# A change to a kernel

A Trainium2 kernel in raw Bass. Each change is traced through the code before it is run; then its result is given, and at the end why.

## The inputs

From the reference program:

~~~python
D_MODEL = 1024
BATCH = 1
SEQ = 256
DEPTH = 1
MIX_WIDTH = D_MODEL
N_MLSTM_HEADS = 4
MLSTM_HEAD_DIM = 128
MLSTM_WIDTH = N_MLSTM_HEADS * MLSTM_HEAD_DIM
N_SB_HEADS = 8
SB_HEAD_DIM = 64
SB_WIDTH = N_SB_HEADS * SB_HEAD_DIM
CONV_WIDTH = 4
MLSTM_CHUNK = 128
SB_BLOCK = 128
PROJ_WIDTH = 4 * MLSTM_WIDTH + 2 * N_MLSTM_HEADS + 3 * SB_WIDTH
PROJ_SPLITS = (2 * MLSTM_WIDTH, 3 * MLSTM_WIDTH, 4 * MLSTM_WIDTH,
               4 * MLSTM_WIDTH + N_MLSTM_HEADS, 4 * MLSTM_WIDTH + 2 * N_MLSTM_HEADS)
MEM_TOKENS = 256
N_XATTN_HEADS = 4
XATTN_HEAD_DIM = D_MODEL // N_XATTN_HEADS
PEER_HEADS = 8
PEER_N_KEYS = 128
PEER_N_EXPERTS = PEER_N_KEYS * PEER_N_KEYS
PEER_TOPK = 16
PEER_QUERY_DIM = 256
PEER_HALF = PEER_QUERY_DIM // 2
PEER_CHUNK = 128
EPS = 1e-6
DEPTH_2 = 2
N_META = 16
D_CONV = 512
CONV_A_WIDTH = 3
DN_HEADS = 4
DN_HEAD_DIM = 128
DN_DIM = DN_HEADS * DN_HEAD_DIM
DN_CONV_WIDTH = 4
DN_CHUNK = 64
D_MIX = D_CONV + DN_DIM
SWA_HEADS = 16
SWA_KV_HEADS = 4
def setup_inputs(seed=0):
    out = dict(first_inputs(seed))
    for name, value in second_inputs(seed + 1).items():
        if name != "x":
            out[name + "_2"] = value
    return out
def setup_inputs(seed=0):
    import zlib
    import numpy as np
    out = dict(_drawn_inputs(seed))
    spreads = {}
    factors = {'conv_b': 2.932,
     'igate_b': 64.0,
     'mlstm_norm_g': 3.519,
     'sb_norm_g': 3.438,
     'xattn_norm_g': 8.0,
     'mem_norm_g': 8.0,
     'ffn_norm_g': 7.608,
     'dn_norm_w_2': 3.315,
     'swa_q_norm_w_2': 8.0,
     'swa_k_norm_w_2': 8.0,
     'swa_sinks_2': 8.0}
    for name, (base, spread) in spreads.items():
        noise = np.random.default_rng([zlib.crc32(name.encode()), seed]).standard_normal(out[name].shape)
        drawn = base * np.exp(spread * noise) if base else spread * noise
        out[name] = __import__('jax').numpy.asarray(drawn.astype(out[name].dtype))
    for name, factor in factors.items():
        out[name] = (out[name] * factor).astype(out[name].dtype)
    return out
~~~

## The kernel

This version passes the check below. Parts that the changes do not touch are left out, as marked.

~~~python
from contextlib import ExitStack
import numpy as np
import concourse.bass as bass
from concourse import mybir
F32 = mybir.dt.float32
F32R = mybir.dt.float32r
U32 = mybir.dt.uint32
ALU = mybir.AluOpType
ACT = mybir.ActivationFunctionType
AX = mybir.AxisListType
P = 128
T1 = 256
T2 = 272
D = 1024
NC = 8
EPS = 1e-6
# ... lines 17 to 19 left out
SLOTW = 2048
# ... lines 21 to 23 left out
VEC = [("mix_g", 8), ("xat_g", 8), ("mem_g", 8), ("ffn_g", 8), ("fin_g", 8), ("conv_w", 32), ("conv_b", 8),
# ... lines 25 to 31 left out
    at, out = 0, {}
# ... lines 33 to 36 left out
VCOL, NVEC = columns(VEC)
# ... lines 38 to 46 left out
PLACE = {key: n for n, key in enumerate(ORDER)}
SHAPE = {name: (kc, f) for name, _, kc, f in STREAM}
N_PQ = PLACE[("pq", 0)]
N_L2 = PLACE[("w_in2", 0)]
N_ALL = len(ORDER)
STAGES = ["mix1", "xat", "peer", "fin", "mix2", "ffn0", "swa", "ffn1"]
# ... lines 53 to 60 left out
class Lane:
# ... lines 62 to 65 left out
    def stage(self, name):
        self.sem, self.name, self.n = self.sems[name], name, 0
    def up(self, *key):
        assert self.marks.get(key, (self.sem,))[0] is self.sem
        self.n += 1
        self.marks[key] = (self.sem, self.n)
        self.ends[self.name] = (self.sem, self.n)
        return self.sem, 1
    def at(self, *key):
        return self.marks[key] if self.final else self.marks.get(key, (self.sem, 0))
    def now(self):
        return self.sem, self.n
    def end(self, name):
        return self.ends.get(name, (self.sem, 0)) if self.final else (self.sem, 0)
    def wait_ge(self, sem, value):
        if value and self.passed.get(sem.name, 0) < value:
            self.passed[sem.name] = value
            self.e.wait_ge(sem, value)
def rounds(items, steps, depth, apart):
    live, todo, n, out = [], list(items), -1, []
# ... lines 86 to 91 left out
        out.append([(it, s) for it, s in live])
# ... lines 93 to 103 left out
def build(nc, d):
    top = ExitStack()
    with top:
        def sbuf(ctx, name, shape, dt=F32):
            return ctx.enter_context(nc.sbuf_tensor(name, shape, dt))
        def sem(name):
            return top.enter_context(nc.semaphore(name))
        T = Lane({s: sem(f"tensor_{s}") for s in STAGES})
        V = Lane({s: sem(f"vector_{s}") for s in STAGES})
        A = Lane({s: sem(f"scalar_{s}") for s in STAGES})
        G = Lane({s: sem(f"gpsimd_{s}") for s in STAGES})
        S = Lane({})
        con = sbuf(top, "con", [P, NCON])
        vec = sbuf(top, "vec", [P, NVEC])
        gates1 = sbuf(top, "gates1", [P, 8, 8])
        gates2 = sbuf(top, "gates2", [P, 8, 8])
        xT = sbuf(top, "xT", [P, NC, T2])
        XR = xT[:, :, 16:T2]
        sqT = sbuf(top, "sqT", [P, NC, T2])
        rsb = sbuf(top, "rsb", [P, T2])
# ... lines 124 to 131 stand in the diff
        mid = top.enter_context(ExitStack())
# ... lines 133 to 139 stand in the diff
            ks = sbuf(ph, "ks", [P, 4, T1])
            vs = sbuf(ph, "vs", [P, 2, 512])
            pre = sbuf(ph, "pre", [P, 2, 3 + T1])
            cacc = sbuf(ph, "cacc", [P, 2, T1])
# ... lines 144 to 151 stand in the diff
            oT = sbuf(ph, "oT", [P, 8, T1])
            eb = [sbuf(ph, f"eb{i}", [P, T1]) for i in range(8)]
            pT = [sbuf(ph, f"pT{i}", [P, 2, T1]) for i in range(4)]
            xst = sbuf(ph, "st", [P, 8, 4])
        mid.close()
# ... lines 157 to 162 stand in the diff
            htok = sbuf(ph, "htok", [P, 2, D])
            idx = sbuf(ph, "idx", [P, 2, P], U32)
# ... lines 165 to 177 stand in the diff
            best = sbuf(ph, "best", [P, 16])
            pos = sbuf(ph, "pos", [P, 16], U32)
            pij = sbuf(ph, "pij", [P, 2, 16], U32)
            pf = sbuf(ph, "pf", [P, 2, 16])
            eid = sbuf(ph, "eid", [P, 2, 16])
            sm = sbuf(ph, "sm", [P, 2])
# ... lines 184 to 190 stand in the diff
            qkv = sbuf(ph, "qkv", [P, 12, T2])
            pre2 = sbuf(ph, "pre2", [P, 2, 3 + T2])
# ... lines 193 to 232 left out
        s_meta, s_mem, s_sub, s_selb = sem("meta_loaded"), sem("mem_loaded"), sem("sub_loaded"), sem("selb_loaded")
# ... lines 234 to 236 left out
        s_w = [sem(f"v{i}_gathered") for i in range(NV_)]
        def C(name, lo=0, hi=None):
            at, n = CCOL[name]
            return con[:, at + lo:at + (n if hi is None else hi)]
        def vcol(name, i, np_=P):
            at, _ = VCOL[name]
            return vec[0:np_, at + i:at + i + 1]
        ident = C("ident")
        eps = C("eps")
# ... lines 246 to 249 left out
        def mm(out, pairs, start=True, stop=True):
            for k, pr in enumerate(pairs):
                ins = T.e.matmul(pr[2] if len(pr) > 2 else out, pr[0], pr[1], start=(start and k == 0),
                                 stop=(stop and k == len(pairs) - 1), skip_group_check=True)
            return ins
# ... lines 255 to 258 left out
        def act(out, in_, func, bias=0.0, scale=1.0, accum=None):
            if accum is None:
                return A.e.activation(out, in_, func, bias=bias, scale=scale)
            return A.e.activation(out, in_, func, bias=bias, scale=scale, accum_out=accum)
        def stt(out, a, s, b, op0, op1):
            return V.e.scalar_tensor_tensor(out=out, in0=a, scalar=s, in1=b, op0=op0, op1=op1)
        def ts(out, a, s1, op0, s2=None, op1=None):
            if op1 is None:
                return V.e.tensor_scalar(out, a, s1, None, op0)
            return V.e.tensor_scalar(out, a, s1, s2, op0, op1)
# ... lines 269 to 271 left out
        def loaded(n):
            return s_slab[n % NSLOT], 16 * (n // NSLOT + 1)
# ... lines 274 to 280 stand in the diff
            kc, f = SHAPE[name]
            return [wbuf(n)[:, q, 0:kc * f].rearrange("p (c f) -> p c f", c=kc) for q in range(2)]
        def split_scalar(n):
            w = slab(n)
            A.wait_ge(*loaded(n))
            if wuser(n) is not None:
                A.wait_ge(*T.at("slab", wuser(n)))
            copyA(wbuf(n)[:, 0, 0:w.shape[1]], w).then_inc(*A.up("whi", n))
        def split_vector(n):
            w, b = slab(n), wbuf(n)
            wd = w.shape[1]
            V.wait_ge(*A.at("whi", n))
            V.e.tensor_tensor(b[:, 1, 0:wd], w, b[:, 0, 0:wd].bitcast(F32), ALU.subtract).then_inc(*V.up("wlo", n))
        def split_tensor(n):
            T.wait_ge(*V.at("wlo", n))
        def ahead(n, split):
            if n < N_PQ:
                split(n + 1)
            elif n < N_L2:
                if n > N_PQ:
                    split(n)
            else:
                for m in ((n + 1, n + 2) if n == N_L2 else (n + 2,)):
                    if m < N_ALL:
                        split(m)
# ... lines 306 to 351 left out
        def gain_scalar(key, src, g, width, hi, c):
            act(hi[:, c, 0:width], src[:, c, 0:width], ACT.Copy, scale=vcol(g, c)).then_inc(*A.up(key, "hi", c))
        def square_scalar(key, src, width, c, sq=sqT):
            act(sq[:, c, 0:width], src[:, c, 0:width], ACT.Square).then_inc(*A.up(key, "sq", c))
        def root_scalar(key, width, bank, rs=rsb):
            A.wait_ge(*T.at(key, "sum"))
            act(rs[:, 0:width], bank[:, 0:width], ACT.Sqrt, bias=eps).then_inc(*A.up(key, "root"))
        def gain_vector(key, src, g, width, split, c):
            hi, lo = split
            V.wait_ge(*A.at(key, "hi", c))
            stt(lo[:, c, 0:width], src[:, c, 0:width], vcol(g, c), hi[:, c, 0:width].bitcast(F32),
                ALU.mult, ALU.subtract).then_inc(*V.up(key, "lo", c))
        def norm_of_vector(key, width, rs=rsb):
            V.wait_ge(*A.at(key, "root"))
            V.e.reciprocal(rs[:, 0:width], rs[:, 0:width]).then_inc(*V.up(key, "rs"))
            V.wait_ge(*V.now())
# ... lines 368 to 371 left out
        def squares_gpsimd(key, width, sq=sqT):
            G.wait_ge(*A.at(key, "sq", 0))
            for c in range(1, NC):
                G.wait_ge(*A.at(key, "sq", c))
                if c > 1:
                    G.wait_ge(*G.now())
                G.e.tensor_tensor(sq[:, 0, 0:width], sq[:, 0, 0:width], sq[:, c, 0:width], ALU.add).then_inc(*G.up(key, "acc"))
        def sum_tensor(key, width, bank, sq=sqT):
            T.wait_ge(*G.at(key, "acc"))
            mm(bank[:, 0:width], [(C("o1024"), sq[:, 0, 0:width])]).then_inc(*T.up(key, "sum"))
        def columns_tensor(key, blocks, bank, rs=rsb):
# ... lines 383 to 386 left out
        def scaled_vector(to, bank, key, width, rs=rsb, np_=P):
# ... lines 388 to 746 left out
        def mix1_scalar():
# ... lines 748 to 774 left out
            for i in (4, 5):
# ... lines 776 to 780 left out
                for j in range(2):
                    A.wait_ge(*T.at("pj", "w_in", i, j))
                    act(vtok[:, j, (i - 4) * 256:(i - 4) * 256 + 256], pbank("w_in", i, j)[:, 0:256], ACT.Copy,
                        scale=rcol[:, j:j + 1]).then_inc(*A.up("ev", "w_in", i, j))
# ... lines 785 to 792 left out
            for x in MIX:
# ... lines 794 to 799 left out
                if i > 11:
                    A.wait_ge(*T.at("pj", name, i, j))
                    act(vs[:, j, (i - 12) * 256:(i - 12) * 256 + 256], pbank(name, i, j)[:, 0:256], ACT.Copy,
                        scale=rcol[:, j:j + 1]).then_inc(*A.up("ev", name, i, j))
            A.wait_ge(*V.at("nm", "col"))
            for x in STK:
# ... lines 806 to 811 left out
                if i > 3:
                    A.wait_ge(*T.at("pj", name, i, j))
                    act(vtm[:, j, (i - 4) * 256:(i - 4) * 256 + 256], pbank(name, i, j)[:, 0:256], ACT.Copy,
                        scale=rcol[:, 2 + j:3 + j]).then_inc(*A.up("ev", name, i, j))
# ... lines 816 to 912 left out
        def stage_wait(q, name):
            for other in (T, V, A, G):
                q.wait_ge(*other.end(name))
# ... lines 916 to 941 left out
        def residual2_vector(c):
            gain_vector("np", XR, "ffn_g", T1, HP, c)
            ts(sqT[:, c, 0:T1], XR[:, c, :], vcol("ffn_g", c), ALU.mult).then_inc(*V.up("np", "xg"))
        def residual2_scalar(c):
            A.wait_ge(*V.at("ev", "wo", c // 2, c % 2))
            gain_scalar("np", XR, "ffn_g", T1, HP[0], c)
            square_scalar("np", XR, T1, c, HSQ)
        def xat_scalar():
            A.stage("xat")
# ... lines 951 to 957 stand in the diff
                    root_scalar("nx", T1, B[2])
# ... lines 959 to 964 left out
            for i in range(4):
                ahead(PLACE["wo", i], split_scalar)
# ... lines 967 to 971 left out
        def xat_gpsimd():
# ... lines 973 to 979 stand in the diff
            return [("choose", n, h, s) for s in range(19)]
        def peer_plan():
            out = scores_of(0) + [("tokens",)]
            out += [x for x in woven([[x] for x in choice_of(0, 0)], scores_of(1), 2)]
            todo = []
            for h in range(1, 7):
                todo += scores_of(h + 1) + choice_of(0, h)
            todo += choice_of(0, 7)
# ... lines 988 to 990 left out
            def pump(steps):
                for x in todo[:steps]:
                    out.append(x)
                    taken.add(x)
                del todo[:steps]
            for q in range(2 * P + LAG):
                if q < 2 * P:
                    n, e_ = divmod(q, P)
                    while ("choose", n, e_ // 16, 18) not in taken:
# ... lines 1000 to 1007 stand in the diff
        PEER = peer_plan()
        def cand_jobs(n, h):
            return [(sv_[:, q, :], si[:, q, :], sc[:, n, 2 * h + q, :], s2[:, q, 0:P]) for q in range(2)]
        def final_jobs():
            return [(best[:, :], pos[:, :], cand[:, :], s2[:, 0, :])]
        def before_choice(n, h):
            return (n, h - 1) if h else (n - 1, 7)
        def choose_vector(n, h, s):
            key = ("ch", n, h)
            pv, pi = pf[:, :, :], pij[:, :, :]
            if s in (0, 6):
                if s == 0:
                    V.wait_ge(*A.at("sc", n, h))
                else:
                    V.wait_ge(*V.at(*key, "cand"))
# ... lines 1023 to 1048 left out
                V.e.tensor_tensor(cand[:, :].rearrange("p (i j) -> p i j", i=16), a, b_, ALU.add).then_inc(*V.up(*key, "cand"))
# ... lines 1050 to 1055 left out
            elif s < 18:
                side, k = divmod(s - 12, 3)
                o3 = oneh[:, side, :].rearrange("p (k i) -> p k i", k=16)
                if k == 0:
                    V.wait_ge(*V.at(*key, "pf"))
                    V.e.tensor_tensor(o3, C("iota").unsqueeze(1).to_broadcast([P, 16, 16]),
                                      pf[:, side, :].unsqueeze(2).to_broadcast([P, 16, 16]), ALU.is_equal).then_inc(*V.up(*key, "hit", side))
                elif k == 1:
                    V.wait_ge(*V.at(*key, "hit", side))
                    V.e.tensor_tensor(o3, o3, sif[:, side, :].unsqueeze(1).to_broadcast([P, 16, 16]), ALU.mult).then_inc(*V.up(*key, "pick", side))
# ... lines 1066 to 1068 left out
            else:
                g = gat[:, n, h, :]
                V.wait_ge(*V.at(*key, "eid", 1))
                stt(eid[:, 0, :], eid[:, 0, :], 128.0, eid[:, 1, :], ALU.mult, ALU.add).then_inc(*V.up(*key, "expert"))
                V.wait_ge(*V.now())
                V.e.tensor_copy(idx[:, n, 16 * h:16 * h + 16], eid[:, 0, :]).then_inc(*V.up("idx", n, h))
                V.wait_ge(*A.at("gexp", n, h))
                V.e.reciprocal(sm[:, 1:2], sm[:, 0:1]).then_inc(*V.up(*key, "rsum"))
# ... lines 1077 to 1085 stand in the diff
                    if j == 0:
                        ahead(N_PQ + h, split_vector)
                    if j < 2:
                        V.wait_ge(*T.at("pj", "pq", h, j))
                        if h > 1:
                            V.wait_ge(*T.at("sc", h - 2))
                        scaled_vector(qpb[h % 2][:, j, :], pbank("pq", h, j)[:, 0:T1], "np", T1).then_inc(*V.up("ev", "pq", h, j))
# ... lines 1093 to 1096 left out
                elif x[0] == "u":
                    q = x[1]
                    n, e_ = divmod(q, P)
                    V.wait_ge(s_u[q % NU], 16 * (q // NU + 1))
# ... lines 1101 to 1127 stand in the diff
                if x[0] == "scores" and x[2] < 2:
                    if x[2] == 0:
                        ahead(N_PQ + x[1], split_scalar)
                elif x[0] == "scores":
                    h = x[1]
                    A.wait_ge(*T.at("sc", h))
                    for n in range(2):
                        copyA(sc[:, n, 2 * h:2 * h + 2, :].rearrange("p a b -> p (a b)"),
                              B[2 + h % 2][:, n * 256:n * 256 + 256]).then_inc(*A.up("sc", n, h))
                elif x[0] == "tokens":
                    A.wait_ge(*V.at("np", "col"))
                    for n in range(2):
                        for half in range(2):
                            A.wait_ge(*T.at("htok", n, half))
                            act(htok[:, n, half * 512:half * 512 + 512], B[4 + 2 * n + half][:, :], ACT.Copy,
                                scale=rcol[:, n:n + 1]).then_inc(*A.up("htok", n, half))
                elif x[0] == "choose" and x[3] == 10:
                    _, n, h, _ = x
                    g = gat[:, n, h, :]
                    A.wait_ge(*V.at("ch", n, h, "gap"))
# ... lines 1148 to 1162 stand in the diff
        def peer_gpsimd():
            stage_wait(G, "xat")
            G.stage("peer")
            for x in PEER:
                if x[0] in ("u", "v"):
                    q = x[1]
                    n, e_ = divmod(q, P)
# ... lines 1170 to 1176 stand in the diff
            T.stage("peer")
            def h_ready(c):
                T.wait_ge(*V.at("np", "lo", c))
            for x in PEER:
                if x[0] == "scores" and x[2] < 2:
                    proj("pq", x[1], x[2], HP, T1, h_ready)
                    if x[1:] == (0, 0):
                        stage_wait(T, "xat")
                        sum_tensor("np", T1, B[2], HSQ)
                elif x[0] == "scores":
                    h = x[1]
                    b = B[2 + h % 2]
                    T.wait_ge(s_sub, 16)
                    T.wait_ge(*V.at("ev", "pq", h, 1))
                    if h > 1:
                        T.wait_ge(*A.at("sc", 1, h - 2))
                        if h == 2:
                            T.wait_ge(*V.at("np", "col"))
                    elif h == 0:
                        T.wait_ge(*A.at("np", "root"))
                    for n in range(2):
# ... lines 1198 to 1203 stand in the diff
                    columns_tensor("np", TB, B[2])
                    for n in range(2):
                        for half in range(2):
                            for q in range(4):
                                ins = tr(B[4 + 2 * n + half][:, q * P:q * P + P], sqT[:, 4 * half + q, n * P:n * P + P], P)
                            ins.then_inc(*T.up("htok", n, half))
# ... lines 1210 to 1221 stand in the diff
                            if n:
                                T.wait_ge(*V.at("peer_x", 0, half))
                            else:
                                T.wait_ge(*V.at("ev", "pq", 7, half))
                            for r in range(4):
                                c = 4 * half + r
# ... lines 1228 to 1274 stand in the diff
            out = rounds([("unit", 0), ("unit", 1)], 9, 2, 1)
# ... lines 1276 to 1281 stand in the diff
                if todo:
                    live.append([todo.pop(0), 0])
                out.append([("chunk", ci, s) for ci, s in live])
# ... lines 1285 to 1287 left out
            out.append([("qe", 0, 0)])
# ... lines 1289 to 1296 left out
        LV = C("lvl").rearrange("p (l i) -> p l i", l=7)
# ... lines 1298 to 1300 left out
        def heads(bank, ln, n=None):
            n = n or ln
# ... lines 1303 to 1324 stand in the diff
            for x in MIX2:
                if x[0] == "pj":
                    proj(x[1], x[2], x[3], HH, T2, an_ready)
# ... lines 1328 to 1338 left out
        def delta_tensor(what, h, s):
            if what == "unit":
                q, sq = h, (bbt, kbe)[h]
# ... lines 1342 to 1404 left out
        def delta_scalar(what, h, s):
            if what == "unit":
                q, base, sq = h, (0, 4)[h], (bbt, kbe)[h]
# ... lines 1408 to 1431 left out
            def at(b, h):
                return b[0:ln, h * ln:h * ln + ln]
# ... lines 1434 to 1634 left out
        def side2_vector(i, j):
# ... lines 1636 to 1644 left out
            else:
# ... lines 1646 to 1652 left out
                elif part == 1:
# ... lines 1654 to 1656 left out
                    ts(cva[:, k, :], ain[:, k, 2:2 + T2], vcol("conv_a", 3 * c + 2), ALU.mult).then_inc(*V.up("ca0", c))
                    V.wait_ge(*V.now())
                    causal3_vector("ca", cva[:, k, :], ain[:, k, :], "conv_a", c)
                    V.e.tensor_tensor(cva[:, k, :], cva[:, k, :], rsb[:, :], ALU.mult).then_inc(*V.up("cas", c))
                else:
                    V.wait_ge(*V.at("cas", c))
                    V.wait_ge(*T.at("an0", "sum"))
                    V.e.tensor_tensor(sqT[:, c, :], b, cva[:, k, :], ALU.mult).then_inc(*V.up("ev", "w_in2", i, j))
                    V.marks["mix2", c] = V.now()
        def side2_scalar(i, j):
            if j == 0:
                ahead(N_L2 + i, split_scalar)
            if i < 6:
                z = sqT[:, 4 + 2 * (i - 4) + j, :]
                A.wait_ge(*V.at("ev", "w_in2", i, j))
                act(z, z, ACT.Silu).then_inc(*A.up("z", 2 * (i - 4) + j))
            elif i < 8:
                conv2_scalar(i, j)
# ... lines 1675 to 1682 stand in the diff
                V.e.memset(pre2[:, i, 0:3], 0.0).then_inc(*V.up("pad2", i))
            for j in range(2):
                conv2_vector(0, j)
            V.wait_ge(*T.at("gates2", 1))
            scaled_vector(be, B[6][0:4, 0:T2], "an0", T2, np_=4).then_inc(*V.up("be_raw"))
            scaled_vector(tmp2, B[7][0:4, 0:T2], "an0", T2, np_=4).then_inc(*V.up("dt_raw"))
            V.wait_ge(*V.now())
            ts(tmp2, tmp2, vcol("dtb", 0, 4), ALU.add).then_inc(*V.up("dtb"))
            V.wait_ge(*V.now())
            stt(gg, tmp2, -1.0, tmp2, ALU.mult, ALU.max).then_inc(*V.up("dabs"))
# ... lines 1693 to 1696 left out
            stt(sp_, tmp2, 0.0, gg, ALU.max, ALU.add).then_inc(*V.up("dsp"))
            V.wait_ge(*V.now())
            V.wait_ge(*A.at("alog"))
            ts(gg, sp_, ea4, ALU.mult, s2=-1.0, op1=ALU.mult).then_inc(*V.up("gg"))
            V.wait_ge(*V.now())
            for ci, (s, ln) in enumerate(CHUNKS):
                V.e.tensor_tensor_scan(bd[:, s:s + ln], C("one272")[0:4, 0:ln], gg[:, s:s + ln], 0.0, ALU.mult, ALU.add).then_inc(*V.up("decay", ci))
# ... lines 1704 to 1711 left out
            for x in MIX2:
                if x[0] == "pj":
                    side2_vector(x[2], x[3])
                elif x[0] == "chunk":
# ... lines 1716 to 1721 stand in the diff
                V.wait_ge(*A.at("m2hi", c))
                V.e.tensor_tensor(HH[1][:, c, :], sqT[:, c, :], HH[0][:, c, :].bitcast(F32), ALU.subtract).then_inc(*V.up("m2lo", c))
            for i in range(4):
                ahead(PLACE["w_out2", i], split_vector)
                for j in range(2):
                    add_x_vector("w_out2", i, j, T2)
                if i:
                    for c in (2 * i - 2, 2 * i - 1):
# ... lines 1730 to 1735 stand in the diff
        def mix2_scalar():
            A.stage("mix2")
# ... lines 1738 to 1742 left out
            act(gg, gg, ACT.Exp, scale=-1.0).then_inc(*A.up("dexp"))
            A.wait_ge(*A.now())
            act(gg, gg, ACT.Ln, bias=1.0).then_inc(*A.up("dln"))
            act(ea4, vcol("alog", 0, 4), ACT.Exp).then_inc(*A.up("alog"))
# ... lines 1747 to 2155 left out
        def swa_vector():
# ... lines 2157 to 2160 left out
            for x in SWA:
# ... lines 2162 to 2170 left out
                elif x[0] == "rcp":
                    rows_ = scaled_parts(x[1])[2]
# ... lines 2173 to 2198 left out
        def swa_scalar():
# ... lines 2200 to 2202 left out
            for x in SWA:
# ... lines 2204 to 2207 left out
                if x[0] == "pj" and x[1] == "sv":
# ... lines 2209 to 2212 left out
                    act(vt2[0:ln, n, i * 256:i * 256 + 256], pbank("sv", i, n)[0:ln, 0:256], ACT.Copy,
                        scale=rcol[0:ln, n:n + 1]).then_inc(*A.up("ev", "sv", i, n))
# ... lines 2215 to 2221 left out
                elif x[0] == "root":
                    _, bank, rows_, _, scale, _ = scaled_parts(x[1])
# ... lines 2224 to 2285 left out
        def gpsimd_program(e, final):
            G.begin(e, final)
# ... lines 2288 to 2294 stand in the diff
            G.stage("swa")
            squares_gpsimd("fn1", T2)
        for program in (tensor_program, vector_program, scalar_program, gpsimd_program):
            program(Dry(), False)
        block = top.enter_context(nc.Block())
# ... lines 2300 to 2314 left out
def constants():
    c = np.zeros((P, NCON), np.float32)
    def put(name, a):
        at, n = CCOL[name]
# ... lines 2319 to 2348 left out
    sq = np.zeros((P, 8, 16))
# ... lines 2350 to 2358 left out
def kernel(**inputs):
# ... lines 2360 to 2368 left out
    vec = np.zeros((P, NVEC), np.float32)
    def put(name, x):
        at, n = VCOL[name]
# ... lines 2372 to 2402 left out
        return np.repeat(x.reshape(D, 4, 1, 64), 2, axis=2).reshape(D, 512)
# ... lines 2404 to 2426 left out
~~~

## The check

Each version is built for the chip and then run in the instruction-level simulator with its race detector on. The run must end, and the outputs must be finite and agree with the reference within bounds. A version can fail by a data race, a semaphore race, a deadlock, NaN or inf, wrong values, a read of memory that it has not written, or a refusal by the build. The simulator fills memory that was never written with NaN and refuses most reads of bytes that still belong to an earlier tile.

## Change 1, to the kernel above

~~~diff
--- before.py
+++ after.py
@@ -124,8 +124,13 @@
         rcol = sbuf(top, "rcol", [P, 8])
         slabs = sbuf(top, "slabs", [P, NSLOT, SLOTW])
         B = [top.enter_context(nc.psum_tensor(f"bank{i}", [P, 512], F32)) for i in range(8)]
+        gfa = sbuf(top, "gfa", [P, 9])
+        WP = sbuf(top, "wp", [P, 2, SLOTW], F32R)
         zero = top.enter_context(ExitStack())
-        WP = sbuf(zero, "wp", [P, 2, SLOTW], F32R)
+        MM = [sbuf(zero, f"mm{q}", [P, NC, T1], F32R) for q in range(2)]
+        sc = sbuf(zero, "sc", [P, 2, 16, P])
+        memT, qk = (sc[:, i, :, :].rearrange("p (c x) b -> p c (x b)", x=2) for i in range(2))
+        HP = MM
         first = top.enter_context(ExitStack())
         WF = [WP, sbuf(first, "wf1", [P, 2, SLOTW], F32R)]
         H1 = [sbuf(first, f"h1{q}", [P, NC, T1], F32R) for q in range(2)]
@@ -133,7 +138,6 @@
         kTm = sbuf(mid, "kTm", [P, 8, T1])
         vtm = sbuf(mid, "vtm", [P, 2, D])
         with ExitStack() as ph:
-            qk = sbuf(ph, "qk", [P, 8, T1])
             vtok = sbuf(ph, "vtok", [P, 2, 512])
             og = sbuf(ph, "og", [P, 4, T1])
             qs = sbuf(ph, "qs", [P, 4, T1])
@@ -144,8 +148,6 @@
             rows = sbuf(ph, "rows", [4, 8, T1])
             ccol = sbuf(ph, "ccol", [P, 2, 4])
             t384 = [sbuf(ph, f"t384_{i}", [P, 384]) for i in range(8)]
-            memT = sbuf(ph, "memT", [P, 8, T1])
-            MM = [sbuf(ph, f"mm{q}", [P, NC, T1], F32R) for q in range(2)]
         mixed = qk
         with ExitStack() as ph:
             qT = sbuf(ph, "qT", [P, 8, T1])
@@ -157,6 +159,10 @@
         first.close()
         NU, NV_, GRP, LAG = 8, 6, 8, 12
         with ExitStack() as ph:
+            qpb = [sbuf(ph, f"qp{i}", [P, 2, T1]) for i in range(2)]
+            s2 = sbuf(ph, "s2", [P, 2, 256])
+            cand = sbuf(ph, "cand", [P, 256])
+            oneh = sbuf(ph, "oneh", [P, 2, 256])
             ur = [sbuf(ph, f"ur{i}", [P, D]) for i in range(NU)]
             vr = [sbuf(ph, f"vr{i}", [P, D]) for i in range(NV_)]
             dg = [sbuf(ph, f"dg{i}", [P, P]) for i in range(8)]
@@ -165,13 +171,7 @@
             gat = sbuf(ph, "gat", [P, 2, 8, 16])
             dots = sbuf(ph, "dots", [P, 2, P])
             acts = sbuf(ph, "acts", [P, 2, P])
-            qpb = [sbuf(ph, f"qp{i}", [P, 2, T1]) for i in range(2)]
-            s2 = sbuf(ph, "s2", [P, 2, 256])
-            cand = sbuf(ph, "cand", [P, 256])
-            oneh = sbuf(ph, "oneh", [P, 2, 256])
-            HP = [sbuf(ph, f"h1p{q}", [P, NC, T1], F32R) for q in range(2)]
             sub = sbuf(ph, "sub", [P, 16, P])
-            sc = sbuf(ph, "sc", [P, 2, 16, P])
             sv_ = sbuf(ph, "sv_", [P, 2, 16])
             si = sbuf(ph, "si", [P, 2, 16], U32)
             sif = sbuf(ph, "sif", [P, 2, 16])
@@ -184,7 +184,7 @@
         zero.close()
         ytok = sqT[:, :, :].rearrange("p c t -> p (c t)")
         HH = [sbuf(top, f"hh{q}", [P, NC, T2], F32R) for q in range(2)]
-        WHL = [sbuf(top, f"whl{i}", [P, 2, SLOTW], F32R) for i in range(3)]
+        WHL = [WP] + [sbuf(top, f"whl{i}", [P, 2, SLOTW], F32R) for i in (1, 2)]
         with ExitStack() as ph:
             ain = sbuf(ph, "ain", [P, 2, 2 + T2])
             cva = sbuf(ph, "cva", [P, 2, T2])
@@ -274,7 +274,7 @@
         def wbuf(n):
             return WF[n % 2] if n < N_PQ else WP if n < N_L2 else WHL[(n - N_L2) % 3]
         def wuser(n):
-            ring, lo = (2, 0) if n <= N_PQ else (1, N_PQ) if n < N_L2 else (3, N_L2)
+            ring, lo = (2, 0) if n <= N_PQ else (1, N_PQ) if n <= N_L2 else (3, N_L2)
             return n - ring if n - ring >= lo else None
         def weights(n):
             name = ORDER[n][0]
@@ -951,7 +951,6 @@
             residual_scalar(NC - 2)
             residual_scalar(NC - 1)
             stage_wait(A, "mix1")
-            A.e.dma_start(sub[:, :, :], d["subT"][:, :, :]).then_inc(s_sub, 16)
             for i in range(4):
                 ahead(PLACE["wq", i], split_scalar)
                 if i == 0:
@@ -973,7 +972,19 @@
             G.stage("xat")
             squares_gpsimd("nx", T1)
             squares_gpsimd("np", T1, HSQ)
-        HSQ = sc[:, 0, :, :].rearrange("p (c x) b -> p c (x b)", x=2)
+        HSQ = memT
+        EARLY = 2 * P - 40
+        BY_VECTOR = [2 * P - 1 - 2 * i for i in range(6)]
+        GROUPS = [[(a, a + GRP) for a in range(0, P, GRP)],
+                  [(a, a + GRP) for a in range(0, P - 16, GRP)] + [(112, 116), (116, 120)] + [(a, a + 2) for a in range(120, P, 2)]]
+        STARTS = {n * P + b - 1: n * P + a for n in range(2) for a, b in GROUPS[n]}
+        GROUP_OF = {n * P + q: n * P + b - 1 for n in range(2) for a, b in GROUPS[n] for q in range(a, b)}
+        vacc = htok[:, 0, :]
+        SQE = sub[:, :, :].rearrange("p a b -> p (a b)")[:, 0:8 * 144].rearrange("p (c t) -> p c t", c=NC)
+        SQL = ytok[:, 1088:1088 + D].rearrange("p (c t) -> p c t", c=NC)
+        GF2 = [s2[:, :, :], oneh[:, :, :]]
+        def gf2(c):
+            return GF2[c // 4].rearrange("p a b -> p (a b)")[:, c % 4 * P:c % 4 * P + P]
         def scores_of(h):
             return [("scores", h, s) for s in range(3)]
         def choice_of(n, h):
@@ -1000,8 +1011,11 @@
                         pump(1)
                     out.append(("u", q))
                     pump(2)
-                    if e_ % GRP == GRP - 1:
+                    if q in STARTS:
                         out.append(("act", q))
+                    if q == EARLY:
+                        assert not todo
+                        out.append(("early",))
                 if q >= LAG:
                     out.append(("v", q - LAG))
             return out
@@ -1077,9 +1091,13 @@
                 V.wait_ge(*V.now())
                 ts(g, g, sm[:, 1:2], ALU.mult).then_inc(*V.up("gat", n, h))
         def peer_vector():
+            V.stage("peer")
+            at, n = VCOL["an0"]
+            fg = VCOL["fin_g"][0]
+            V.e.tensor_tensor(gfa[:, 0:8], vec[:, at:at + n], vec[:, fg:fg + n], ALU.mult).then_inc(*V.up("gfa"))
+            ts(gfa[:, 8:9], eps, EPS, ALU.mult).then_inc(*V.up("eps2"))
+            norm_of_vector("np", T1)
             stage_wait(V, "xat")
-            V.stage("peer")
-            norm_of_vector("np", T1)
             for x in PEER:
                 if x[0] == "scores":
                     h, j = x[1], x[2]
@@ -1101,27 +1119,82 @@
                     V.wait_ge(*A.at("htok", n, 1))
                     u_ = ur[q % NU][:, :]
                     V.e.tensor_tensor_reduce(u_, u_, htok[:, n, :], 1.0, 0.0, ALU.mult, ALU.add, dots[:, n, e_:e_ + 1]).then_inc(*V.up("dot", q))
+                elif x[0] == "early":
+                    early_vector()
                 elif x[0] == "act":
                     n, e_ = divmod(x[1], P)
-                    gs = slice(e_ - GRP + 1, e_ + 1)
+                    gs = slice(STARTS[x[1]] % P, e_ + 1)
                     V.wait_ge(*A.at("gelu", x[1]))
                     V.wait_ge(*V.at("gat", n, e_ // 16))
                     V.e.tensor_tensor(acts[:, n, gs], acts[:, n, gs], gat[:, n, :, :].rearrange("p h k -> p (h k)")[:, gs],
                                       ALU.mult).then_inc(*V.up("act", x[1]))
-                elif x[0] == "v" and x[1] % P == P - 1:
-                    n = x[1] // P
-                    for half in range(2):
-                        V.wait_ge(*T.at("y", x[1], half))
-                        if n:
-                            V.wait_ge(*T.at("yT", 0, 1))
+                elif x[0] == "v":
+                    q = x[1]
+                    n, e_ = divmod(q, P)
+                    if q in BY_VECTOR:
+                        rows_, a_ = vr[q % NV_][:, :], acts[:, n, e_:e_ + 1]
+                        V.wait_ge(s_w[q % NV_], 16 * (q // NV_ + 1))
+                        V.wait_ge(*V.at("act", GROUP_OF[q]))
+                        if q == min(BY_VECTOR):
+                            ts(vacc, rows_, a_, ALU.mult).then_inc(*V.up("vacc", q))
                         else:
-                            V.wait_ge(*T.at("htok", 1, 1))
-                        V.e.tensor_copy(ytok[:, half * 512:half * 512 + 512], B[4 + 2 * n + half][:, :]).then_inc(*V.up("ytok", n, half))
-                        V.wait_ge(*T.at("yT", n, half))
-                        xs = XR[:, 4 * half:4 * half + 4, n * P:n * P + P]
-                        V.e.tensor_tensor(xs, B[half][:, :].rearrange("p (c t) -> p c t", c=4), xs, ALU.add).then_inc(*V.up("peer_x", n, half))
+                            V.wait_ge(*V.at("vacc", q - 2))
+                            stt(vacc, rows_, a_, vacc, ALU.mult, ALU.add).then_inc(*V.up("vacc", q))
+                    if e_ == P - 1:
+                        added_vector(n)
+        def added_vector(n):
+            for half in range(2):
+                hs = slice(half * 512, half * 512 + 512)
+                V.wait_ge(*T.at("y", last_of(n), half))
+                if n:
+                    V.wait_ge(*T.at("yT", 0, 1))
+                    V.wait_ge(*V.at("vacc", 2 * P - 1))
+                    V.e.tensor_tensor(ytok[:, hs], B[6 + half][:, :], vacc[:, hs], ALU.add).then_inc(*V.up("ytok", n, half))
+                else:
+                    V.wait_ge(*T.at("htok", 1, 1))
+                    V.e.tensor_copy(ytok[:, hs], B[4 + half][:, :]).then_inc(*V.up("ytok", n, half))
+            for half in range(2):
+                V.wait_ge(*T.at("yT", n, half))
+                xs = XR[:, 4 * half:4 * half + 4, n * P:n * P + P]
+                V.e.tensor_tensor(xs, B[half][:, :].rearrange("p (c t) -> p c t", c=4), xs, ALU.add).then_inc(*V.up("peer_x", n, half))
+        def last_of(n):
+            return max(q for q in range(n * P, n * P + P) if q not in BY_VECTOR)
+        def early_vector():
+            at = VCOL["an0"][0]
+            for c in range(NC):
+                ts(gf2(c), C("o1024"), vcol("fin_g", c), ALU.mult, s2=vcol("fin_g", c), op1=ALU.mult).then_inc(*V.up("gf2", 0, c))
+            for c in range(NC):
+                V.wait_ge(*V.at("gf2", 0, c))
+                stt(gf2(c), C("o1024"), EPS, gf2(c), ALU.mult, ALU.add).then_inc(*V.up("gf2", 1, c))
+            split_vector(N_L2)
+            for c in range(NC):
+                V.wait_ge(*A.at("early", "hi", c))
+                stt(HH[1][:, c, 16:144], XR[:, c, 0:P], gfa[:, c:c + 1], HH[0][:, c, 16:144].bitcast(F32),
+                    ALU.mult, ALU.subtract).then_inc(*V.up("early", "lo", c))
+                V.wait_ge(*A.at("early", "meta", c))
+                stt(HH[1][:, c, 0:16], xT[:, c, 0:16], vec[:, at + c:at + c + 1], HH[0][:, c, 0:16].bitcast(F32),
+                    ALU.mult, ALU.subtract).then_inc(*V.up("early", "metalo", c))
+            split_vector(N_L2 + 1)
+        def early_scalar():
+            split_scalar(N_L2)
+            A.wait_ge(*V.at("gfa"))
+            A.wait_ge(s_meta, 16)
+            A.wait_ge(*V.at("peer_x", 0, 1))
+            A.wait_ge(*V.at("ch", 1, 7, 3, 1))
+            for c in range(NC):
+                act(HH[0][:, c, 16:144], XR[:, c, 0:P], ACT.Copy, scale=gfa[:, c:c + 1]).then_inc(*A.up("early", "hi", c))
+                act(HH[0][:, c, 0:16], xT[:, c, 0:16], ACT.Copy, scale=vcol("an0", c)).then_inc(*A.up("early", "meta", c))
+            act(SQE, xT[:, :, 0:144], ACT.Square).then_inc(*A.up("early", "sq"))
+            split_scalar(N_L2 + 1)
+        def early_tensor():
+            T.wait_ge(*A.at("early", "sq"))
+            T.wait_ge(*V.at("gf2", 1, 7))
+            mm(B[2][:, 16:144], [(C("o1024"), SQE[:, c, 16:144]) for c in range(NC)])
+            mm(B[3][:, 16:144], [(gf2(c), SQE[:, c, 16:144]) for c in range(NC)])
+            mm(B[3][:, 0:16], [(C("o1024"), SQE[:, c, 0:16]) for c in range(NC)]).then_inc(*T.up("early"))
         def peer_scalar():
             stage_wait(A, "xat")
+            A.e.dma_start(sub[:, :, :], d["subT"][:, :, :]).then_inc(s_sub, 16)
             A.stage("peer")
             root_scalar("np", T1, B[2])
             for x in PEER:
@@ -1148,15 +1221,17 @@
                     if n + h:
                         A.wait_ge(*V.at("gat", *before_choice(n, h)))
                     act(g, g, ACT.Exp, accum=sm[:, 0:1]).then_inc(*A.up("gexp", n, h))
+                elif x[0] == "early":
+                    early_scalar()
                 elif x[0] == "act":
                     n, e_ = divmod(x[1], P)
-                    gs = slice(e_ - GRP + 1, e_ + 1)
+                    gs = slice(STARTS[x[1]] % P, e_ + 1)
                     A.wait_ge(*V.at("dot", x[1]))
                     act(acts[:, n, gs], dots[:, n, gs], ACT.Gelu).then_inc(*A.up("gelu", x[1]))
-                elif x[0] == "v":
+                elif x[0] == "v" and x[1] not in BY_VECTOR:
                     q = x[1]
                     n, e_ = divmod(q, P)
-                    A.wait_ge(*V.at("act", q - q % GRP + GRP - 1))
+                    A.wait_ge(*V.at("act", GROUP_OF[q]))
                     if q > 7:
                         A.wait_ge(*T.at("y", q - 8, 1))
                     act(dg[q % 8][:, :], ident, ACT.Copy, scale=acts[:, n, e_:e_ + 1]).then_inc(*A.up("diag", q))
@@ -1170,7 +1245,8 @@
                     buf, used, loads = (ur, NU, s_u) if x[0] == "u" else (vr, NV_, s_w)
                     G.wait_ge(*V.at("idx", n, e_ // 16))
                     if q >= used:
-                        G.wait_ge(*(V.at("dot", q - NU) if x[0] == "u" else T.at("y", q - NV_, 1)))
+                        G.wait_ge(*(V.at("dot", q - NU) if x[0] == "u" else
+                                    V.at("vacc", q - NV_) if q - NV_ in BY_VECTOR else T.at("y", q - NV_, 1)))
                     G.e.indirect_dma_start(buf[q % used][:, :], None, d[x[0]][:, :],
                                            bass.IndirectOffsetOnAxis(ap=idx[:, n, e_:e_ + 1], axis=0)).then_inc(loads[q % used], 16)
         def peer_tensor():
@@ -1198,6 +1274,8 @@
                         for j in range(2):
                             ins = mm(b[:, (2 * n + j) * P:(2 * n + j + 1) * P], [(qpb[h % 2][:, j, n * P:n * P + P], sub[:, 2 * h + j, :])])
                     ins.then_inc(*T.up("sc", h))
+                elif x[0] == "early":
+                    early_tensor()
                 elif x[0] == "tokens":
                     T.wait_ge(*V.at("np", "xg"))
                     T.wait_ge(*A.at("sc", 1, 0))
@@ -1210,12 +1288,13 @@
                 elif x[0] == "v":
                     q = x[1]
                     n, e_ = divmod(q, P)
-                    T.wait_ge(*A.at("diag", q))
-                    T.wait_ge(*A.at("htok", 1, 1))
-                    T.wait_ge(s_w[q % NV_], 16 * (q // NV_ + 1))
-                    for half in range(2):
-                        mm(B[4 + 2 * n + half][:, :], [(dg[q % 8][:, :], vr[q % NV_][:, half * 512:half * 512 + 512])],
-                           e_ == 0, e_ == P - 1).then_inc(*T.up("y", q, half))
+                    if q not in BY_VECTOR:
+                        T.wait_ge(*A.at("diag", q))
+                        T.wait_ge(*A.at("htok", 1, 1))
+                        T.wait_ge(s_w[q % NV_], 16 * (q // NV_ + 1))
+                        for half in range(2):
+                            mm(B[4 + 2 * n + half][:, :], [(dg[q % 8][:, :], vr[q % NV_][:, half * 512:half * 512 + 512])],
+                               e_ == 0, q == last_of(n)).then_inc(*T.up("y", q, half))
                     if e_ == P - 1:
                         for half in range(2):
                             T.wait_ge(*V.at("ytok", n, half))
@@ -1228,47 +1307,31 @@
                                 ins = tr(B[half][:, r * P:r * P + P], ytok[:, c * P:c * P + P], P)
                             ins.then_inc(*T.up("yT", n, half))
         def fin_vector():
+            V.stage("fin")
+            for c in range(NC):
+                V.wait_ge(*A.at("an0", "hi", c))
+                stt(HH[1][:, c, 144:T2], XR[:, c, P:T1], gfa[:, c:c + 1], HH[0][:, c, 144:T2].bitcast(F32),
+                    ALU.mult, ALU.subtract).then_inc(*V.up("an0", "lo", c))
             stage_wait(V, "peer")
-            V.stage("fin")
-            for c in range(1, NC, 2):
-                V.wait_ge(*V.at("peer_x", 1, c // 4))
-                V.e.tensor_tensor(sqT[:, c, 0:T1], XR[:, c, :], XR[:, c, :], ALU.mult).then_inc(*V.up("nf", "sq", c))
-            norm_of_vector("nf", T1)
-            V.wait_ge(*T.at("nf", "sum"))
-            for c in range(NC):
-                stt(XR[:, c, :], XR[:, c, :], vcol("fin_g", c), rsb[:, 0:T1], ALU.mult, ALU.mult).then_inc(*V.up("nf", "n", c))
-                if c > 1:
-                    gain_vector("an0", xT, "an0", T2, HH, c - 2)
-            for c in (NC - 2, NC - 1):
-                gain_vector("an0", xT, "an0", T2, HH, c)
-            split_vector(N_L2)
-            ahead(N_L2, split_vector)
+            split_vector(N_L2 + 2)
             norm_of_vector("an0", T2)
         def fin_scalar():
+            A.stage("fin")
+            for half in range(2):
+                A.wait_ge(*V.at("peer_x", 1, half))
+                for c in range(4 * half, 4 * half + 4):
+                    act(HH[0][:, c, 144:T2], XR[:, c, P:T1], ACT.Copy, scale=gfa[:, c:c + 1]).then_inc(*A.up("an0", "hi", c))
+                if half == 0:
+                    A.wait_ge(*T.at("yT", 1, 1))
+                act(SQL[:, 4 * half:4 * half + 4, :], XR[:, 4 * half:4 * half + 4, P:T1], ACT.Square).then_inc(*A.up("an0", "sq", half))
             stage_wait(A, "peer")
-            A.stage("fin")
-            for c in range(0, NC, 2):
-                A.wait_ge(*V.at("peer_x", 1, c // 4))
-                act(sqT[:, c, 0:T1], XR[:, c, :], ACT.Square).then_inc(*A.up("nf", "sq", c))
-            root_scalar("nf", T1, B[2])
-            split_scalar(N_L2)
-            A.wait_ge(s_meta, 16)
-            for c in range(NC):
-                A.wait_ge(*V.at("nf", "n", c))
-                gain_scalar("an0", xT, "an0", T2, HH[0], c)
-                square_scalar("an0", xT, T2, c)
-            ahead(N_L2, split_scalar)
-            root_scalar("an0", T2, B[2])
-        def fin_gpsimd():
-            G.stage("fin")
-            squares_gpsimd("an0", T2)
+            split_scalar(N_L2 + 2)
+            A.wait_ge(*T.at("an0", "sum"))
+            act(rsb[:, 16:T2], B[3][:, 16:T2], ACT.Sqrt, bias=gfa[:, 8:9]).then_inc(*A.up("an0", "root_x"))
+            act(rsb[:, 0:16], B[3][:, 0:16], ACT.Sqrt, bias=eps).then_inc(*A.up("an0", "root"))
+            act(rsf, B[2][:, 16:T2], ACT.Sqrt, bias=eps).then_inc(*A.up("nf", "root"))
         def fin_tensor():
-            stage_wait(T, "peer")
             T.stage("fin")
-            for c in range(NC):
-                T.wait_ge(*(V if c % 2 else A).at("nf", "sq", c))
-                ins = mm(B[2][:, 0:T1], [(C("o1024"), sqT[:, c, 0:T1])], c == 0, c == NC - 1)
-            ins.then_inc(*T.up("nf", "sum"))
         NL = [[i for i, q in enumerate(LEVELS) if q < ln] for _, ln in CHUNKS]
         CSTEPS = [9 + 4 * (len(x) - 1) for x in NL]
         def delta_rounds(idle):
@@ -1276,6 +1339,8 @@
             out = [[x + (s,) for x, s in r] for r in out]
             out += [[("bd", 0, 0)]] + [[("bd", h - 1, 1), ("bd", h, 0)] for h in range(1, 4)] + [[("bd", 3, 1)]]
             out += [[] for _ in range(max(0, idle - len(out)))]
+            for c in range(NC):
+                out[9 + c] = out[9 + c] + [("xs", c, 0)]
             out += [[("be", 0, 0)]] + [[("be", h - 1, 1), ("be", h, 0)] for h in range(1, 4)] + [[("be", 3, 1), ("kbe", 0, 0)]]
             live, todo = [], [1, 2, 0]
             while live or todo:
@@ -1303,22 +1368,29 @@
             return bank[0:ln, 0:4 * n].rearrange("p (h i) -> p h i", h=4)
         def wide(x):
             return x.unsqueeze(1).to_broadcast([x.shape[0], 4, x.shape[1]])
+        rsf = cva[:, 0, 0:T1]
+        gates2f = gates1
         def an_ready(c):
             T.wait_ge(*V.at("an0", "lo", c))
+        def an_sums_tensor():
+            T.wait_ge(*A.at("an0", "sq", 1))
+            mm(B[2][:, 144:T2], [(C("o1024"), SQL[:, c, :]) for c in range(NC)])
+            mm(B[3][:, 144:T2], [(gf2(c), SQL[:, c, :]) for c in range(NC)]).then_inc(*T.up("an0", "sum"))
         def mix2_tensor():
             T.stage("mix2")
             for i in range(4):
                 for j in range(2):
                     proj("w_in2", i, j, HH, T2, an_ready)
                     if (i, j) == (0, 0):
-                        T.wait_ge(*A.at("nf", "root"))
-                        sum_tensor("an0", T2, B[2])
+                        an_sums_tensor()
                     elif (i, j) == (0, 1):
-                        T.wait_ge(*V.at("gates2_g"))
+                        T.wait_ge(*V.at("gates2_f"))
                         for half in range(2):
-                            mm(B[6 + half][0:4, 0:T2], [(gates2[:, c, 4 * half:4 * half + 4], xT[:, c, :]) for c in range(NC)]).then_inc(*T.up("gates2", half))
+                            hs = slice(4 * half, 4 * half + 4)
+                            mm(B[6 + half][0:4, 16:T2], [(gates2f[:, c, hs], XR[:, c, :]) for c in range(NC)])
+                            mm(B[6 + half][0:4, 0:16], [(gates2[:, c, hs], xT[:, c, 0:16]) for c in range(NC)]).then_inc(*T.up("gates2", half))
             T.wait_ge(*V.at("decay", 2))
-            T.wait_ge(*A.at("an0", "root"))
+            T.wait_ge(*A.at("nf", "root"))
             for ci, (s, ln) in enumerate(CHUNKS):
                 ins = mm(B[3][0:ln, 4 * ci:4 * ci + 4], [(bd[:, s:s + ln], ident[0:4, 0:4])])
             ins.then_inc(*T.up("dcols"))
@@ -1675,8 +1747,10 @@
         def mix2_vector():
             V.stage("mix2")
             at, n = VCOL["an0"]
+            V.e.tensor_tensor(gates2f[:, :, :], gates2[:, :, :], gfa[:, 0:8].unsqueeze(2).to_broadcast([P, 8, 8]),
+                              ALU.mult).then_inc(*V.up("gates2_g"))
             V.e.tensor_tensor(gates2[:, :, :], gates2[:, :, :], vec[:, at:at + n].unsqueeze(2).to_broadcast([P, 8, 8]),
-                              ALU.mult).then_inc(*V.up("gates2_g"))
+                              ALU.mult).then_inc(*V.up("gates2_f"))
             for i in range(2):
                 V.e.memset(ain[:, i, 0:2], 0.0).then_inc(*V.up("za2", i))
             for i in range(2):
@@ -1716,6 +1790,8 @@
                     chunk_vector(x[1], x[2])
                 elif x[0] == "rec":
                     rec_vector(x[1], x[2])
+                elif x[0] == "xs":
+                    final_norm_vector(x[1])
                 else:
                     delta_vector(*x)
             for c in range(NC):
@@ -1730,6 +1806,14 @@
                         gain_vector("fn0", xT, "fn0", T2, FF[0][0], c)
             for c in (NC - 2, NC - 1):
                 gain_vector("fn0", xT, "fn0", T2, FF[0][0], c)
+        def final_norm_vector(c):
+            if c == 0:
+                V.wait_ge(*A.at("nf", "root"))
+                V.e.reciprocal(rsf, rsf).then_inc(*V.up("nf", "rs"))
+                V.wait_ge(*V.now())
+                V.wait_ge(*T.at("gates2", 1))
+            x = XR[:, c, :]
+            stt(x, x, vcol("fin_g", c), rsf, ALU.mult, ALU.mult).then_inc(*V.up("nf", "n", c))
         def mixed2_added(q, c):
             q.wait_ge(*V.at("ev", "w_out2", c // 2, c % 2))
             q.wait_ge(*V.at("m2lo", 7))
@@ -2288,7 +2372,6 @@
             mix1_gpsimd()
             xat_gpsimd()
             peer_gpsimd()
-            fin_gpsimd()
             mix2_gpsimd()
             G.stage("ffn0")
             squares_gpsimd("an1", T2)
~~~

### Trace

1. Diff, in order.
- `gfa`, `WP` go to `top`. `MM`, `sc` go to `zero`; `memT`, `qk` become views of `sc`; `HP = MM`.
- `qpb`, `s2`, `cand`, `oneh` lead the peer phase.
- `WHL[0]` becomes `WP`, and `wuser(N_L2)` becomes N_L2-1.
- The `subT` DMA moves behind `stage_wait(A, "xat")`.
- New constants: `EARLY` = 216, `BY_VECTOR` = {255, 253, ..., 245}, variable groups, `vacc`, `SQE` (in `sub`), `SQL` (in `sqT`), `gf2` (in `s2` and `oneh`).
- `peer_*` gain early work on `HH`, banks 2 and 3, and splits N_L2 and N_L2+1. Six rows go to the vector engine.
- `fin_*` are rewritten and `fin_gpsimd` is removed. The sums move to `an_sums_tensor`. `rsf` is a view of `cva`, `gates2f` is `gates1`, and `final_norm_vector` runs as `xs` steps.

2. Layout, in bytes per partition from the end of `WP`. `MM` is 2*8*256*4 = 16384, at 0..16384. `sc` is 2*16*128*4 = 16384, at 16384..32768. After `first.close()` the peer phase starts at 32768: `qpb` 32768..36864, `s2` 36864..38912, `cand` 38912..39936, `oneh` 39936..41984, `ur` from 41984. After `zero.close()`: `HH` is 2*8704, at 0..17408. `WHL[1]` is 2*2048*4 = 16384, at 17408..33792. `WHL[2]` is 33792..50176, its half 0 being 33792..41984.

3. Is `HH` safe to write early? It covers `MM` and the first 1024 bytes of `sc` (n = 0, head 0). `early_scalar` waits for `peer_x` 0,1 and `("ch", 1, 7, 3, 1)`. The token-0 choices are over and, by `assert not todo`, all score steps were listed before. `MM` was last read by the `pq` projections, whose results fed those choices. The write is ordered.

4. Is `WHL[1]` safe in the early section? It covers the rest of `sc` and 1024 bytes of `qpb[0]`. The last score copy and the last token-1 search feed `ch 1 7 3 1`, and `qpb[0]` was last read by scores of head 6. It ends at 33792, before `s2`, so neither `gf2` nor `ur` is hit.

5. Is `WP` safe for N_L2? With `n <= N_L2`, `wuser` gives N_L2-1, so `A.wait_ge(*T.at("slab", wuser(n)))` covers the last `pq` use of `WP`. Ordered.

6. Do early items deadlock? At q = 216 `early_vector` writes `gf2`, then `split_vector(N_L2)` waits for `whi`. The scalar queue's earlier items reach v 203, which needs group 200..207, already issued by the vector queue. `peer_x` 0,1 came at q = 139. The tensor queue waits for `early sq` and `gf2 1 7`; neither needs a later tensor item. No cycle.

7. Groups: token 1 has starts 128..., up to 240..244, 244..248, then pairs 248..256. `GROUP_OF[245]` = 247, and `act` 247 is issued at q = 247, before v 245 at q = 257. The chain is 245, 247, ..., 255, each waiting for `vacc` q-2. `last_of(1)` = 254, so `stop` is set there, and `y 254` exists. Slot reuse waits for `vacc` only if q-6 is in `BY_VECTOR`; 245+6 = 251 and so on are covered. `vacc` overlays `htok[:, 0, :]`, whose last reader was the dot at q = 127 on the same engine, with later waits on `dot`. Closed.

8. Values of the fused norm. `gf2` = o*g*g, then plus o*EPS; the sum is mean(g²x²) + EPS*mean(x²), and the root adds `gfa[:, 8:9]` = EPS². That is the two norms composed. The hi and lo parts use `gfa`, the meta columns `an0`. Consistent.

9. Who reads `gf2` last? Not `early_tensor`, but `an_sums_tensor`: `mm(B[3][:, 144:T2], [(gf2(c), SQL[:, c, :]) ...])`. This runs in `mix2_tensor` after `proj("w_in2", 0, 0, ...)`. So `s2` (36864..38912) and `oneh` (39936..41984) must live until then.

10. Who writes 36864..41984 after the peer phase? `fin_scalar` runs `stage_wait(A, "peer")` and then `split_scalar(N_L2 + 2)`. `wbuf(N_L2+2)` is `WHL[2]`, and `copyA(wbuf(n)[:, 0, 0:w.shape[1]], w)` with a width up to 2048 fills 33792..41984. That covers both `gf2` buffers whole. Even a slab narrower than 2048 but wider than 768 columns reaches `s2`.

11. Does any wait order this write behind the read of step 9? `stage_wait` covers `T.end("peer")`, the last tensor mark of the peer stage, `yT 1 1`; the `gf2` matmuls come later, in stage mix2. `wuser(N_L2+2)`: ring 3, N_L2-1 < N_L2, so None, and no tensor wait. `loaded` waits for the slab DMA only; the load's own gate is left out, but its slot is freed by earlier splits rather than by the sums as far as the printed lines show. The one wait on the sums, `A.wait_ge(*T.at("an0", "sum"))`, stands after the split on the scalar queue.

12. Does the other direction order them, read behind write? The tensor queue waits for `an0 sq 1`, `an0 lo`, and N_L2's `wlo`; all come before this copy on the scalar queue or do not depend on it. The copy and the `gf2` matmuls are unordered both ways. The tensor queue has a whole projection (0,0) before the sums, so the copy likely lands first and weights replace `gf2`. The engines have separate instruction streams that meet only at semaphores, as the Trainium skill states in its architecture overview, so nothing else orders them.

13. Remaining places. `SQL` takes columns 1088..2112 of `sqT`, clear of the 0..1024 read as `ytok`. `rsf` in `cva` starts beyond 50176, in old `ur` space, and is written after `stage_wait(A, "peer")`. `gates2` is rewritten after its same-engine read with no wait. `xs` waits for `gates2 1` before changing `XR`. `dcols` into bank 3 waits for `nf root`.

14. Forecast: the first fault should be the scalar copy of slab N_L2+2 into `WHL[2]` half 0 against the tensor reads of `gf2` in `s2` and `oneh`. It is unordered on every schedule, so the race detector should report it before the wrong denominators show in an output. Residual doubt is the stack order of allocations and the left-out load lines.

Verdict before the run: it fails with a data race (chance of passing: 8 in 100).

### Result

The version failed with a data race.

~~~text
RaceCondition: Single-core race (core 0)
READ(s2) without proper synchronization with prior op WRITE(whl2) which is Activation instruction #593, but this READ is only synchronized with Activation instructions through #592.
Prior Instruction I-5176 : ACT Activation wait:S[slab0_loaded]>=192 out=[dt.float32r@whl2_set:[[4096, 128], [1, 2048]]] in=[dt.float32@slabs_set:[[8192, 128], [1, 2048]], 0, 1, 0] func=ActivationFunctionType.Copy  update:S[scalar_fin]++1
Current Instruction I-11918 :  PE Matmult out=[dt.float32@bank3_set+144:[[512, 128], [1, 128]]] in=[dt.float32@sqT_set+1088:[[2176, 128], [1, 128]], dt.float32@s2_set:[[512, 128], [1, 128]]] start_tensor_calc=True stop_tensor_calc=False tile_size=(128, 128) tile_position=(0, 0) 
~~~

## Trying a fix

Steps 9 to 11 found this fault. Activation #593, I-5176, writes `whl2`, half 0 of `WHL[2]`; Matmult I-11918 reads `s2` for bank 3 columns 144 onward, ordered only through #592. The copy needs the existing `an0 sum` wait before it, which also covers `oneh`.

~~~diff
--- before.py
+++ after.py
@@ -1326,6 +1326,6 @@
                 act(SQL[:, 4 * half:4 * half + 4, :], XR[:, 4 * half:4 * half + 4, P:T1], ACT.Square).then_inc(*A.up("an0", "sq", half))
             stage_wait(A, "peer")
+            A.wait_ge(*T.at("an0", "sum"))
             split_scalar(N_L2 + 2)
-            A.wait_ge(*T.at("an0", "sum"))
             act(rsb[:, 16:T2], B[3][:, 16:T2], ACT.Sqrt, bias=gfa[:, 8:9]).then_inc(*A.up("an0", "root_x"))
             act(rsb[:, 0:16], B[3][:, 0:16], ACT.Sqrt, bias=eps).then_inc(*A.up("an0", "root"))
~~~

The mark `an0 sum` sits on the last `gf2` matmul, so the copy now follows every read of `s2` and `oneh`. No cycle appears: those sums need slab N_L2, split early, and the `an0 lo` marks, which the vector queue issues before it waits for the moved copy. No space or wait count is added. The remaining risk is a second fault behind the first, likely in left-out lines of mix2. Chance of passing: 77 in 100.

The patched version passed the check.

The run confirms that placing the copy behind `an0 sum` closes the race and that no deadlock or second fault appears in the check; the patched version was not run on a chip. It is a cure: the order is needed while `WHL[2]` overlaps `s2` and `oneh`. It gives up the overlap of this copy, and of the vector split that waits for it, with projection (0, 0) and the sums.

## Why change 1 failed

The deciding rule is that engines order each other only through semaphores (the Trainium skill's architecture overview). A wait on an engine's marks of a closed stage covers no read that this engine issues in a later stage.

Before the change, the tensor queue read no sum weights from `s2` or `oneh`. Their readers were peer-stage instructions, which `stage_wait(A, "peer")` covers, and the sums took their weights from `C("o1024")`, in `con`.

A chip could sum with projection weights in place of `gf2` and get wrong denominators; not run.

The trace in hindsight. Steps 9 to 11 decided it and hold. Recounted, 33792 + 2048*4 = 41984, and 768 columns end at 36864, where `s2` begins. The result settles two doubts: the stack placement of step 2 does make `whl2` overlap `s2`, and the slab is 2048 columns wide. Step 11's remark that the load's slot "is freed by earlier splits" rested on left-out lines, and step 12's "the copy likely lands first" was a guess about timing; the verdict did not need that guess. The patched version passed with only the order of the copy and the wait exchanged, so no second fault stood behind the first in this check. Step 7 is wrong in a detail: it has each row of the chain wait for `vacc` q-2, but row 245 is `min(BY_VECTOR)`, which starts the sum with `ts` and has no such wait; the verdict did not rest on it.

To carry over. When a change stores values in a phase's buffers and reads them after that phase is closed, add up which later allocation takes those bytes, and find what orders each write to those bytes, here a weight-split copy, behind the last read; otherwise keep the values in bytes that nothing takes before that read.
